# Two modulated mixer layers, then moba, ffn, mla and ffn

A Trainium2 kernel in Tile, and a series of changes to it. Each change is traced through the code, then its result is given.

The kernel runs `first_layer` twice, with adaptive modulation from `c2`, recurrent steps, attention and gated branches, and then `moba`, `ffn`, `mla` and a second `ffn` over 256 tokens held in `h`. Large projections split each operand into a high and a low F32R part, and `mm3` sums three products per block in a PSUM bank. PSUM is shared through the tags "acc", "sc", "tr" and "pv" with two banks each, and SBUF pools hold weights, constants and per-layer tiles under tags with fixed slot counts. The strings in `PLAN` fix the order in which the steps of a layer are traced. Tile derives the semaphores from the accesses, while `after` and `row` add edges that pin the issue order of chosen matmuls and loads.

## The inputs

The reference program's inputs, by name, type and shape:

~~~text
x: float32 [1, 256, 1024]
c: float32 [1, 1024]
ctx: float32 [1, 256, 1024]
c_ctx: float32 [1024]
w_ada: float32 [2, 1024, 3072]
b_ada: float32 [2, 3072]
g_norm: float32 [2, 1024]
w_in: float32 [2, 1024, 3344]
w_s: float32 [2, 4, 128, 128]
b_s: float32 [2, 4, 128]
g_q: float32 [2, 64]
g_k: float32 [2, 64]
b_gates: float32 [2, 16]
g_head: float32 [2, 256]
w_out: float32 [2, 1024, 1024]
g_final: float32 [1024]
norm_mix_2: float32 [2, 1024]
norm_ffn_2: float32 [2, 1024]
norm_final_2: float32 [1024]
a_w_qkv_2: float32 [1, 1024, 3072]
a_w_o_2: float32 [1, 1024, 1024]
b_w_in_2: float32 [1, 1024, 672]
b_q_norm_2: float32 [1, 384]
b_w_uq_2: float32 [1, 384, 1536]
b_kv_norm_2: float32 [1, 256]
b_w_ukv_2: float32 [1, 256, 2048]
b_w_o_2: float32 [1, 1024, 1024]
c_w_qkv_2: float32 [0, 1024, 9216]
c_w_o_2: float32 [0, 1024, 1024]
d_w_qkv_2: float32 [0, 1024, 3072]
d_w_o_2: float32 [0, 1024, 1024]
ffn_w_gate_2: float32 [2, 1024, 2816]
ffn_conv_w_2: float32 [2, 3, 2816]
ffn_conv_b_2: float32 [2, 2816]
ffn_w_up_2: float32 [2, 1024, 2816]
ffn_w_down_2: float32 [2, 2816, 1024]
~~~

## The kernel

This version passes the check below. Parts that the changes do not touch are left out, as marked.

~~~python
import math
from contextlib import ExitStack
import numpy as np
import concourse.bass as bass
import concourse.tile as tile
from concourse import mybir
from concourse._compat import with_exitstack
F32 = mybir.dt.float32
F32R = mybir.dt.float32r
AF = mybir.ActivationFunctionType
OP = mybir.AluOpType
AX = mybir.AxisListType
D = 1024
KT = 8
DFF = 2816
NF = 22
EPS = 1e-6
NEG = -1e30
SZ = [256, 256, 256, 512, 128, 128, 512, 256, 256, 256, 256, 256, 16]
OFF = np.concatenate([[0], np.cumsum(SZ)]).astype(int)
(AU, AV, AZ, BQ, BK, BV, BZ, CQ, CK, CV, CO, CZ, CG) = [int(o) for o in OFF[:-1]]
def _cols(*spans):
    return np.concatenate([np.arange(a, a + n) for a, n in spans])
GATE_ORDER = np.array([0, 1, 2, 3, 8, 9, 10, 11, 4, 5, 6, 7, 12, 13, 14, 15])
T_CHUNKS = [
# ... lines 26 to 30 left out
ADA_TILES = np.concatenate([[8 + 2 * q, 9 + 2 * q, 2 * q, 2 * q + 1] for q in range(4)] + [range(16, 24)])
FP_COLS = _cols((CO, 128), (CZ, 128), (CO + 128, 128), (CZ + 128, 128),
                (AU, 128), (AZ, 128), (AU + 128, 128), (AZ + 128, 128), (BZ, 512))
PLAN = {
    "start": "s d0 b l0 d1 w0 l1 d2 t0 l2 d3 w1 t1 l3 d4 t2 l4 d5 w2 t3 l5 d6 t4 l6 d7 w3 t5 l7 t6 t7",
    0: "a20 a21 a22 a23 a30 d04 k a31 g20 d05 a32 a33 a00 g21 a01 s g30 a02 q r00 r01 g31 a03 r11 r10 g00 g01 d12 "
        "r20 d11 g40 r21 a10 a11 n3 n2 g10 r31 r30 m0 g50 a12 g51 g41 a13 m1 g11 b3 y0 y1 b1 n0 n1 c2 c1 c0 c3 b0 "
        "b2 y4 y3 y2 y6 d10 y7 y5",
    1: "q a00 a01 k s g00 g50 r01 r00 g01 a02 r11 a03 r10 r21 r31 g20 g21 g10 g11 r20 m0 r30 g30 a10 g51 n0 a11 "
        "g31 g40 n1 a12 a13 m1 c1 g41 y1 b1 y0 b0 c0 y5 y4 y7 y3 y6 y2",
    "moba": "p0 p1 p2 h0 h1 p3 h3 h2 x h4 h5 h9 h8 h6 p4 h7 p5 v0 h11 | h10 o0 v1 h13 v2 h12 o2 o1 h14 h15 v3 o3",
    "mla": "q0 k0 k2 k3 k4 k1 k5 k6 h2 q1 q2 h3 k7 u0 h0 h4 h1 q3 v0 h7 h9 h10 h14 h13 h5 h8 h11 u1 o0 h12 v2 h6 v1 "
        "o2 o1 h15 v3 o3",
}
POOL_LO = {}
FWD = [2, 3, 0, 1]
BWD = [3, 2, 1, 0]
@with_exitstack
def tile_two_blocks(ctx: ExitStack, tc: tile.TileContext, A, out, dbg=None):
    nc = tc.nc
    V, S, G, PE = nc.vector, nc.scalar, nc.gpsimd, nc.tensor
    dbg = dbg or {}
    def tap(name, ap):
        if name in dbg:
            nc.sync.dma_start(dbg[name], ap)
    wpool = ctx.enter_context(tc.tile_pool(name="w", bufs=1))
    psum = ctx.enter_context(tc.tile_pool(name="psum", bufs=2, space=bass.MemoryType.PSUM))
    def bank(tag):
        return psum.tile([128, 512], F32, name=tag)
    base = ctx.enter_context(tc.tile_pool(name="base", bufs=1))
    first = ExitStack()
    consts = base
    def const(name):
        ap = A[name]
        t = consts.tile(list(ap.shape), F32, name="c_" + name)
        nc.sync.dma_start(t, ap)
        return t
    consts1 = first.enter_context(tc.tile_pool(name="consts1", bufs=1, side="right", reuse_waits="tile"))
    last_mm, last_tr, last_load = [None], [None], [None]
    def after(ins):
        return tc.issue_after(ins) if ins else ExitStack()
    def mm(o, lhsT, rhs, start=True, stop=True):
        last_mm[0] = PE.matmul(o, lhsT, rhs, start=start, stop=stop).ins
    last_row = {}
    def row(products, kind=None):
        for i, p in enumerate(products):
            with after(last_mm[0] if i else last_row.get(kind)):
                mm(*p)
        last_row[kind] = last_mm[0] if kind else None
    def load(t, src):
        last_load[0] = nc.sync.dma_start(t, src).ins
    def mm3(o, terms):
        n = len(terms)
        for i, (sh, sl, mh, ml) in enumerate(terms):
            mm(o, sh, mh, i == 0, False)
            mm(o, sl, mh, False, False)
            mm(o, sh, ml, False, i == n - 1)
    def stream(pieces, ncol, tiles, sh, sl, tags):
        ps = {t: bank(tag) for t, tag in zip(tiles, tags)}
        for i, w in enumerate(pieces):
            for t in tiles:
                stream_on(ps[t], i, w, ncol, t, sh, sl)
        return ps
# ... lines 94 to 102 left out
    def split(hi, lo, src, lo_eng=None):
        S.copy(hi, src)
        (lo_eng or V).tensor_tensor(lo, src, hi.bitcast(F32), op=OP.subtract)
    def w_load(src):
        st = wpool.tile([128, src.shape[-1]], F32, name="st", bufs=4)
        load(st, src)
        return st
    def w_split(st, on_pool):
        hi = wpool.tile(list(st.shape), F32R, name="wh", bufs=5)
        lo = wpool.tile(list(st.shape), F32R, name="wl", bufs=5)
        split(hi, lo, st, G if on_pool else V)
        return hi, lo
    def fetch(src, pieces, key=None):
        r, a = [], 0
        for i, p in enumerate(pieces):
            r.append(w_split(w_load(src[:, a:a + p]), str(i) in POOL_LO.get(key, "")))
            a += p
        assert a == src.shape[-1]
        return r
    x0 = consts1.tile([128, KT, 512], F32, name="xres")
# ... lines 123 to 125 left out
    def transpose(o, i):
        last_tr[0] = PE.transpose(o, i, ident[:i.shape[0], :i.shape[0]]).ins
    def col_bcast(o, col):
        transpose(o, col.to_broadcast([128, 128]))
    ones = consts.tile([128, 128], F32, name="ones")
    G.memset(ones, 1.0)
    nhalf = consts.tile([128, 16], F32, name="nhalf")
    G.memset(nhalf, -0.5)
    msk0 = consts.tile([128, 2, 128], F32, name="c_masks")
    consts = consts1
    def rsqrt_into(dst, ss, mean_scale, eps, tmp):
        n = dst.shape[-1]
        V.tensor_scalar(tmp, ss, mean_scale, eps, op0=OP.mult, op1=OP.add)
        G.tensor_tensor(dst, tmp, nhalf[:, :n], op=OP.pow)
    def xtile():
        return consts.tile([128, KT, 512], F32, name="xres")
    mods = {}
    def ada_mm(ps, i, st):
        h, i = divmod(i, 2)
        for u in range(4):
            r = slice(u * 32, u * 32 + 32)
            w = st[u // 2][:, u % 2 * 256:u % 2 * 256 + 256] if type(st) is list else st[:, u * 256:(u + 1) * 256]
            mm(ps[r, h * 256:(h + 1) * 256], s32[:, 4 * i + u, :], w, i == 0, i == 1)
    def ada_rows(l, j, ps):
        mod, gm = mods[l]
        rows = consts.tile([128, 512], F32, name="adarows", bufs=1)
        S.copy(rows, ps)
        pt = bank("tr")
        for i in range(4):
            transpose(pt[:, i * 128:(i + 1) * 128], rows[:, i * 128:(i + 1) * 128])
        jj = slice(j * 4, j * 4 + 4)
        V.reduce_sum(mod[:, jj, :], pt.rearrange("p (i u r) -> p i r u", u=4, r=32)[:, :, 0:2, :], axis=AX.X)
        V.tensor_tensor(mod[:, jj, :], mod[:, jj, :], bada[:, l, jj].unsqueeze(2).to_broadcast([128, 4, 2]), op=OP.add)
        if j < 4:
            gs = slice(j * 2, j * 2 + 2)
            V.scalar_tensor_tensor(gm[:, gs, :], mod[:, j * 4:j * 4 + 2, :], 1.0,
                                   gnorm[:, l, gs].unsqueeze(2).to_broadcast([128, 2, 2]), op0=OP.add, op1=OP.mult)
    def ada_src(l, j, i):
        return A["w_ada"][j - 4 if l == 0 else 2 + j, :, i * 1024:(i + 1) * 1024]
    def ada(l, j):
        ps = bank("acc")
        for i in range(4):
            ada_mm(ps, i, w_load(ada_src(l, j, i)))
        ada_rows(l, j, ps)
    c2 = const("cvec")
    bada = const("b_ada")
    gnorm = const("g_norm")
    bada1 = consts.tile([128, 8], F32, name="bada1")
    G.tensor_scalar(bada1.rearrange("p (a b) -> p a b", b=2),
                    bada[:, 0, 0:16].rearrange("p (a b) -> p a b", b=4)[:, :, 0:2], 1.0, None, op0=OP.add)
    for l in range(2):
        mods[l] = (consts.tile([128, 24, 2], F32, name=f"mod{l}"), consts.tile([128, 8, 2], F32, name=f"gm{l}"))
    s32 = consts.tile([128, 8, 32], F32, name="s32")
    G.memset(s32, 0.0)
    with tc.tile_pool(name="ada", bufs=1, side="right", reuse_waits="tile") as sb:
        th = sb.tile([128, 8, 2], F32, name="sil_t")
        S.activation(th, c2, AF.Tanh, scale=0.5)
        V.scalar_tensor_tensor(th, th, 1.0, c2, op0=OP.add, op1=OP.mult)
        V.tensor_scalar(s32[:, :, 0:2], th, 0.5, None, op0=OP.mult)
    idle = bank("sc")
    for _ in range(34):
        mm(idle[:, 0:128], ones, ones)
    late = {}
    gsec = base.tile([128, 6, 8], F32, name="c_g_sec")
    def late_consts():
        nc.sync.dma_start(gsec, A["g_sec"])
        late["tri"] = const("tri")
        late["ropeq"] = const("rope_lat")
        late["bg"] = const("b_gates")
        late["gh"] = const("g_head")
        late["ends"] = const("ends")
        nc.sync.dma_start(msk0, A["masks"])
        mskp = consts.tile([128, 2, 128], F32, name="mskp")
        G.tensor_scalar(mskp[:, 0], msk0[:, 1], -1.0, None, op0=OP.mult)
        G.tensor_scalar(mskp[:, 1], msk0[:, 0], -1.0, None, op0=OP.mult)
        late["mskp"] = mskp
    class Squares:
        def __init__(self, n, sb, acc, sq, eps=EPS):
            self.n, self.sb, self.acc, self.sq, self.k, self.eps = n, sb, acc(), sq, 0, eps
            self.nt = n // 128
        def small(self, name):
            return self.sb.tile([128, self.nt], F32, name=name, bufs=2)
        def columns(self, acc, u):
            for t in range(self.nt):
                c = 2 * (u * self.nt + t)
                mm(self.ps[:, c:c + 2], acc[:, t * 128:(t + 1) * 128], ones[:, 0:2])
            return self.ps[:, 2 * u * self.nt:2 * (u + 1) * self.nt].rearrange("p (t u) -> p t u", u=2)[:, :, 0]
# ... lines 213 to 227 left out
        def mean(self, dst):
            V.scalar_tensor_tensor(dst, self.columns(self.last, 1), 1.0 / D, self.head, op0=OP.mult, op1=OP.add)
        def rstd(self, name):
            rc, m = self.small(name), self.small("sqm")
            self.m = m
            self.mean(m)
            G.tensor_tensor(rc, m, nhalf[:, :self.nt], op=OP.pow)
            return rc
    def inv_rows(rr, cols):
        n = cols.shape[-1]
        rr = rr[:, :n * 64].rearrange("p (a b) -> p a b", b=64)
        V.reciprocal(cols, cols)
        V.tensor_copy(rr, cols.unsqueeze(2).to_broadcast([128, n, 64]))
        pt = bank("tr")
        for p in range(n // 2):
            transpose(pt[:, p * 128:(p + 1) * 128], rr[:, 2 * p:2 * p + 2, :].rearrange("p a b -> p (a b)"))
        return pt[:, :n * 64]
    def bcast4(rc):
        pb = bank("tr")
        for t in range(4):
            col_bcast(pb[:, t * 128:(t + 1) * 128], rc[:, t:t + 1])
        return pb
    mod_rows = {}
    def first_layer(l, ncx, x, rc):
# ... lines 252 to 255 left out
        sb = es.enter_context(tc.tile_pool(name=f"L{l}", bufs=1, side="right", reuse_waits="tile"))
        T2 = lambda: sb.tile([128, 512], F32, name="t2", bufs=5)
        TG = lambda: sb.tile([128, ntok], F32, name="tg", bufs=3)
# ... lines 259 to 261 left out
        xnh = xy.tile([128, KT, 512], F32R, name="xyh")
        xnl = xy.tile([128, KT, 512], F32R, name="xyl")
# ... lines 264 to 275 left out
        gqk = sb.tile([128, 2, 2, 64], F32, name="c_g_qk")
        bsr = sb.tile([128, 2, 128], F32, name="c_b_s")
        ws = sb.tile([128, 4, 128], F32, name="c_w_s")
        def layer_consts():
            for t, n in ((gqk, "g_qk"), (bsr, "b_s"), (ws, "w_s")):
                nc.sync.dma_start(t, A[n][:, l])
        def fetch_t(ci):
            n = 2 * len(T_CHUNKS[ci])
            return fetch(A[f"w_in_t{ci}"][l], [n] * 4, f"t{l}{ci}")
        if l == 0:
            def ada_tiles(q):
                if q < 2:
                    return [wpool.tile([128, 1024], F32R, name=n, bufs=5).bitcast(F32) for n in ("wh", "wl") * 2]
                if q == 2:
                    return [sb.tile([128, 1024], F32R, name=n).bitcast(F32) for n in ("kh", "kl")] + \
                        [sb.tile([128, 1024], F32, name=n) for n in ("kx", "hsum")]
                t = sb.tile([128, 2, 1024], F32, name="qkT")
                return [t[:, 0], t[:, 1], sb.tile([128, 1024], F32R, name="qs", bufs=1).bitcast(F32),
                        sb.tile([128, 1024], F32, name="vn")]
            n1 = len(T_CHUNKS[1])
            wa, w1 = {}, []
            def load_a(k):
                if k % 2 == 0:
                    tiles = ada_tiles(k // 2)
                    wa[k], wa[k + 1] = tiles[:2], tiles[2:]
                for i, t in enumerate(wa[k]):
                    with after(last_load[0]):
                        load(t, A["w_ada0"][k, :, i * 1024:(i + 1) * 1024])
            def load_w(q):
                with after(last_load[0]):
                    w1.append(w_load(A["w_in_t1"][0, :, 2 * q * n1:2 * (q + 1) * n1]))
            for q in range(4):
                load_a(2 * q)
                load_w(q)
                load_a(2 * q + 1)
            with after(last_load[0]):
                late_consts()
                layer_consts()
            sq0 = Squares(512, consts, T2, T2)
            for k in range(KT):
                sq0.add(x[:, k, :])
            rb = TG()
            acc = {}
            pss1 = {}
            def st_d(k):
                ps = acc[k] = bank("acc")
                for i in range(2):
                    ada_mm(ps, i, wa[k][i])
            def st_s():
                acc["r"] = sq0.rstd("rcx")
            def st_b():
                pb = bcast4(acc["r"])
                S.copy(rb, pb)
            def st_l(k):
                rows = consts.tile([128, 512], F32, name="adarows", bufs=1)[:, :256]
                S.copy(rows, acc[k][:, :256])
                pt = bank("tr")
                for i in range(2):
                    transpose(pt[:, i * 128:(i + 1) * 128], rows[:, i * 128:(i + 1) * 128])
                ks = k + k // 2 * 2
                m = mod[:, ks:ks + 3:2, :]
                V.reduce_sum(m, pt[:, :256].rearrange("p (i u r) -> p i r u", u=4, r=32)[:, :, 0:2, :], axis=AX.X)
                V.tensor_scalar(gm[:, k, :], mod[:, ks, :], bada1[:, k:k + 1], gnorm[:, l, k:k + 1], op0=OP.add, op1=OP.mult)
                sh = mod[:, ks + 2, :]
                V.tensor_scalar(sh, sh, bada[:, l, ks + 2:ks + 3], None, op0=OP.add)
                u = T2()
                for i in (1, 0):
                    c = slice(i * 256, i * 256 + 256)
                    V.scalar_tensor_tensor(u[:, c], x[:, k, c], gm[:, k, i:i + 1], rb[:, c], op0=OP.mult, op1=OP.mult)
                    S.activation(xnh[:, k, c], u[:, c], AF.Identity, bias=sh[:, i:i + 1])
                    V.scalar_tensor_tensor(xnl[:, k, c], u[:, c], sh[:, i:i + 1], xnh[:, k, c].bitcast(F32),
                                           op0=OP.add, op1=OP.subtract)
            def st_w(q):
                w1[q] = w_split(w1[q], False)
            def st_t(k):
                hi, lo = w1[k // 2]
                c = slice(k % 2 * n1, k % 2 * n1 + n1)
                for i, t in enumerate(order):
                    if k == 0:
                        pss1[t] = bank(("pv", "pv", "sc", "sc")[i])
                    ts = slice(t * 128, t * 128 + 128)
                    mm(pss1[t], xnh[:, k, ts], hi[:, c], k == 0, False)
# ... lines 358 to 371 left out
        for i, nm in enumerate("qk"):
            t = sb.tile([128, 2, 2, 64], F32, name="tab" + nm)
# ... lines 374 to 376 left out
        def t_chunk(ci, w, tiles):
            return stream(w, len(T_CHUNKS[ci]), tiles, xnh, xnl, ["acc", "acc", "sc", "sc"])
        def t_pairs(ci, w, tiles):
            for i in range(0, len(tiles), 2):
                pss = stream(w, len(T_CHUNKS[ci]), tiles[i:i + 2], xnh, xnl, ["acc", "acc"])
                for t in tiles[i:i + 2]:
                    yield t, pss[t]
        kx = sb.tile([128, 4, 256], F32, name="kx")
        gts = sb.tile([128, 4, 16], F32, name="gts")
        va = sb.tile([128, 4, 4, 65], F32, name="va")
        G.memset(va[:, :, :, 64:65], 1.0)
        vb = sb.tile([128, 4, 2, 64], F32, name="vb")
        kh = sb.tile([128, 2, 512], F32R, name="kh")
        kl = sb.tile([128, 2, 512], F32R, name="kl")
        qkT = sb.tile([128, 4, 4, 128], F32, name="qkT")
        vn = sb.tile([128, ntile, 256], F32, name="vn")
        QT = {}
        rq = sb.tile([128, 4, 8], F32, name="rq")
# ... lines 395 to 406 left out
        for t in order:
# ... lines 408 to 413 left out
            ss = sb.tile([128, 2], F32, name="ssk", bufs=2)
            V.reduce_sum(ss, sq[:, :128].rearrange("p (h d) -> p h d", d=64), axis=AX.X)
            tm = sb.tile([128, 2], F32, name="tmk", bufs=2)
            rk = sb.tile([128, 2], F32, name="rk", bufs=2)
# ... lines 418 to 420 left out
            k2 = sb.tile([128, 2, 2, 64], F32, name="k2", bufs=2)
# ... lines 422 to 432 left out
        for t in oorder:
# ... lines 434 to 437 left out
            ss = sb.tile([128, 8], F32, name="ssq", bufs=2)
            V.reduce_sum(ss, sq.rearrange("p (h d) -> p h d", d=64), axis=AX.X)
            tm = sb.tile([128, 8], F32, name="tmq", bufs=2)
# ... lines 441 to 452 left out
            QT[t] = sb.tile([128, 512], F32, name="qo", bufs=ntile)
            S.copy(QT[t], pt)
        def chunk_k():
            for t, ps in t_pairs(0, fetch_t(0), order):
                S.activation(kx[:, t, :], ps[:, 0:256], AF.Copy, scale=0.125)
                V.tensor_tensor(gts[:, t, :], ps[:, 256:272], bg[:, l, :], op=OP.add)
                pt = bank("tr")
                for p in range(2):
                    transpose(pt[:, p * 128:(p + 1) * 128], kx[:, t, p * 128:(p + 1) * 128])
                S.copy(qkT[:, t, 2:4, :], pt[:, 0:256].rearrange("p (a b) -> p a b", b=128))
        b = sb.tile([128, 2, 4, 4], F32, name="bcum")
        R = sb.tile([128, 2, 4, 4], F32, name="R")
        Mc = sb.tile([128, 2, 4, 4], F32, name="Mc")
        ex = sb.tile([128, 4, 2, 4, 4], F32, name="ex")
        def gate_stats():
            li = sb.tile([128, 4, 8], F32, name="li")
            V.tensor_copy(li, gts[:, :, 0:8])
            f = gts[:, :, 8:16]
            nf = sb.tile([128, 4, 8], F32, name="nf")
            V.scalar_tensor_tensor(nf, f, -1.0, f, op0=OP.mult, op1=OP.min)
            ef = sb.tile([128, 4, 8], F32, name="ef")
            S.activation(ef, nf, AF.Exp)
            S.activation(ef, ef, AF.Ln, bias=1.0)
            lf = sb.tile([128, 4, 8], F32, name="lf")
# ... lines 477 to 483 left out
            bend = sb.tile([128, 4, 8], F32, name="bend")
# ... lines 485 to 488 left out
            for d in range(2):
# ... lines 490 to 495 left out
                Mr = sb.tile([4, 512], F32, name=f"Mr{d}")
                be = sb.tile([4, 8], F32, name=f"be{d}")
                V.tensor_copy(be, pe_[0:4, 0:8])
                mrow = sb.tile([4, 8], F32, name=f"mrow{d}")
# ... lines 500 to 516 left out
            Me = sb.tile([128, 2, 4, 4], F32, name="Me")
            V.tensor_copy(Me, pe2[:, 0:32].rearrange("p (d c h) -> p d c h", d=2, h=4))
            mp = sb.tile([128, 2, 4, 4], F32, name="mp")
# ... lines 520 to 529 left out
        def chunk_q():
            for t, ps in t_pairs(2, fetch_t(2), oorder):
# ... lines 532 to 542 left out
                mu = sb.tile([128, 4], F32, name="mu", bufs=2)
# ... lines 544 to 547 left out
                va_ = sb.tile([128, 4], F32, name="va_", bufs=2)
                V.reduce_sum(va_, u[:, 256:512].rearrange("p (h d) -> p h d", d=64), axis=AX.X)
                tm = sb.tile([128, 4], F32, name="tmv", bufs=2)
                rs = sb.tile([128, 4], F32, name="rsv", bufs=2)
# ... lines 552 to 555 left out
        def f_block(w):
            ps = bank("acc")
            hi, lo = w
            mm3(ps[:, :ntok], [(hi[:, k * 128:(k + 1) * 128], lo[:, k * 128:(k + 1) * 128],
                                xnh[:, k, :ntok], xnl[:, k, :ntok]) for k in range(KT)])
            return ps[:, :ntok]
        def silu2(dst, ps):
            th = TG()[:, :ntok]
            S.activation(th, ps, AF.Tanh, scale=0.5)
            V.scalar_tensor_tensor(dst, th, 1.0, ps, op0=OP.add, op1=OP.mult)
        gh4 = sb.tile([128, 2], F32, name="gh4")
        G.tensor_scalar(gh4, gh[:, l, :], 0.25, None, op0=OP.mult)
        hsum = sb.tile([128, ntile, 256], F32, name="hsum")
        Cst = [[sb.tile([128, 130], F32, name=f"C{d}{p}") for p in range(2)] for d in range(2)]
# ... lines 570 to 574 left out
        def scores(c):
            ps = [bank("sc"), bank("sc")]
            row([(ps[q][:, p * 128:(p + 1) * 128], qkT[q * 64:q * 64 + 64, c, 2 + p, :], qkT[q * 64:q * 64 + 64, c, p, :])
                 for p in range(2) for q in (1, 0)], "scores")
            return ps
        HP = [0, 2, 1, 3]
        def rstep(i, d):
            c = (FWD if d == 0 else BWD)[i]
            emit = ncx or c < 2
            if emit:
# ... lines 585 to 601 left out
                n3 = sb.tile([128, 4, 65], F32, name="n3", bufs=2)
# ... lines 603 to 611 left out
                den = sb.tile([128, 4], F32, name="den", bufs=2)
# ... lines 613 to 624 left out
            if i < 3:
                wv = sb.tile([128, 4, 65], F32, name="wv", bufs=2)
# ... lines 627 to 640 left out
        def head_norm(c):
# ... lines 642 to 644 left out
            ss = sb.tile([128, 4], F32, name="ssh", bufs=2)
            V.reduce_sum(ss, sq.rearrange("p (h d) -> p h d", d=64), axis=AX.X)
            tm = sb.tile([128, 4], F32, name="tmh", bufs=2)
            rs = sb.tile([128, 4], F32, name="rsh", bufs=2)
            rsqrt_into(rs, ss, 1.0 / 64, EPS, tm)
            V.tensor_tensor(h3, h3, rs.unsqueeze(2).to_broadcast([128, 4, 64]), op=OP.mult)
        def y_c(c):
            pt = bank("tr")
            for p in range(2):
                transpose(pt[:, p * 128:(p + 1) * 128], hsum[:, c, p * 128:(p + 1) * 128])
            for p in range(2):
                gg = gate[:, 6 + p, c * 128:(c + 1) * 128]
                V.scalar_tensor_tensor(gg, pt[:, p * 128:(p + 1) * 128], gh4[:, p:p + 1], gg, op0=OP.mult, op1=OP.mult)
        obs, att = {}, {}
        def attend(t, i):
            keys = slice(0, 512) if t < 2 else slice(256, 512)
            ktl = [0, 1, 2, 3] if t < 2 else [2, 3]
            nk = 128 * len(ktl)
            j, p = divmod(i, 2)
            if i == 0:
                qs = sb.tile([128, 2, 512], F32R, name="qs", bufs=1 if ncx else 2)
                for u in range(2):
                    own, oth = slice(u * 64, u * 64 + 64), slice(64 - u * 64, 128 - u * 64)
                    S.copy(qs[own, u, :], QT[t][own, :])
                    V.tensor_tensor(qs[oth, u, :], QT[t][own, :], qs[own, u, :].bitcast(F32), op=OP.subtract)
                obs[t] = sb.tile([128, 512], F32, name="qo", bufs=ntile)
                att[t] = qs, sb.tile([128, 8], F32, name="dn", bufs=2), {}
            qs, dn, po = att[t]
            if p == 0:
                po[j] = bank("pv")
            PT = []
            for u in range(2):
                h = 2 * i + u
                c = slice(i * 128, (i + 1) * 128)
                ps = bank("sc")
                mm(ps[:, :nk], qs[:, u, c], kh[:, j, keys], True, False)
                mm(ps[:, :nk], qs[:, u, c], kl[:, j, keys], False, True)
                nb = sb.tile([128, 1], F32, name="nb", bufs=4)
                V.reduce_max(nb, ps[:, :nk], axis=AX.X, negate=True)
                P = sb.tile([128, 512], F32, name="P", bufs=2)
                S.activation(P[:, :nk], ps[:, :nk], AF.Exp, bias=nb, accum_out=dn[:, h:h + 1])
                pt = bank("tr")
                for k in range(len(ktl)):
                    transpose(pt[:, k * 128:(k + 1) * 128], P[:, k * 128:(k + 1) * 128])
                PT.append(sb.tile([128, 512], F32, name="PT", bufs=3))
                S.copy(PT[u][:, :nk], pt[:, :nk])
            row([(po[j][u * 64:u * 64 + 64, p * 128:(p + 1) * 128], vb[:, kt, j, :], PT[u][:, k * 128:(k + 1) * 128],
                  k == 0, k == len(ktl) - 1) for k, kt in enumerate(ktl) for u in (1, 0)])
            if p:
                oj = obs[t][:, j * 256:(j + 1) * 256]
                S.copy(oj, inv_rows(T2(), dn[:, j * 4:j * 4 + 4]))
                V.tensor_tensor(oj, po[j][:, :256], oj, op=OP.mult)
        def y_b(t):
            gg = gate[:, 2:6, t * 128:(t + 1) * 128]
            V.scalar_tensor_tensor(gg, obs[t].rearrange("p (a b) -> p a b", b=128), 0.5, gg, op0=OP.mult, op1=OP.mult)
# ... lines 700 to 719 left out
        def g_mlp(p):
            ps = bank("sc")
            row([(ps[q * 64:q * 64 + 64, c * 128:(c + 1) * 128], vn[:, c, (2 * p + q) * 64:(2 * p + q + 1) * 64],
                  ws[:, 2 * p + q, :]) for c in range(ntile) for q in range(2)])
# ... lines 724 to 728 left out
        def y_split(k):
            if not y:
                wo.append(fetch(A["w_out"][l, 0], [1024, 1024], f"w{l}0"))
                y.extend(xy.tile([128, KT, 512], F32R, name=n) for n in ("xyh", "xyl"))
            split(y[0][:, k, :ntok], y[1][:, k, :ntok], gate[:, k, :])
            korder.append(k)
# ... lines 735 to 743 left out
        else:
            gsq = consts.tile([128, 8, 2], F32, name="gsq")
            G.memset(gsq[:, :, 0], 1.0)
            G.tensor_tensor(gsq[:, :, 1], gsec[:, 0], gsec[:, 0], op=OP.mult)
            epst = consts.tile([128, 2], F32, name="epst")
# ... lines 749 to 751 left out
            g01 = consts.tile([128, 8], F32, name="g01")
            G.tensor_tensor(g01, gsec[:, 0], gsec[:, 1], op=OP.mult)
            hh, hl = yh[:, :, 256:512], yl[:, :, 256:512]
        if ncx:
            gt = {4: ada_tiles(2), 5: ada_tiles(3), 3: []}
            for n, m in (("qo", ntile), ("PT", 3), ("P", 1)):
                gt[3] += [sb.tile([128, 512], F32, name=n, bufs=m if n != "P" else 2) for _ in range(m)]
# ... lines 759 to 764 left out
        for i in range(4):
            w = wo
            wo = fetch(A["w_out"][l, i + 1], [1024, 1024], f"w{l}{i + 1}") if i < 3 else None
            for q in range(2):
                fb = 2 * i + q
                hi, lo = w[q]
                ps = bank("acc")
                mm3(ps[:, :ntok], [(hi[:, k * 128:(k + 1) * 128], lo[:, k * 128:(k + 1) * 128],
                                    yh[:, k, :ntok], yl[:, k, :ntok]) for k in korder])
                if ncx:
                    xr = TG()
                    nc.sync.dma_start(xr, A["xc"][:, fb, :])
                else:
                    xr = x[:, fb, :]
                for j in range(ntok // 256):
                    s = slice(j * 256, j * 256 + 256)
                    V.scalar_tensor_tensor(xo[:, fb, s], ps[:, s], mod[:, 16 + fb, j:j + 1], xr[:, s],
                                           op0=OP.mult, op1=OP.add)
                if ncx:
                    sqs.add(xo[:, fb, :ntok])
                else:
                    xk, g = x[:, fb, :256], g01[:, fb:fb + 1]
                    S.activation(hh[:, fb, :], xk, AF.Copy, scale=g)
                    V.scalar_tensor_tensor(hl[:, fb, :], xk, g, hh[:, fb, :].bitcast(F32), op0=OP.mult, op1=OP.subtract)
                    sq = TG()
                    S.activation(sq, xk, AF.Square)
                    for t in range(2):
                        mm(psq[t][:, 0:2], sq[:, t * 128:(t + 1) * 128], gsq[:, fb, :], fb == 0, fb == KT - 1)
        if ncx:
            pa = {}
            def left_mm(j):
                pa[j] = bank(("acc", "acc", "sc")[j - 3])
                for i in range(4):
                    ada_mm(pa[j], i, gt[j][i])
            with after(last_mm[0]):
                left_mm(4)
            with after(last_mm[0]):
                rc = sqs.rstd("rcx")
            with after(last_mm[0]):
                left_mm(5)
            with after(last_mm[0]):
                rc = bcast4(rc)
            with after(last_tr[0]):
                left_mm(3)
            mod_rows.update({k: (lambda j=j: ada_rows(1, j, pa[j])) for k, j in ((1, 3), (3, 4), (5, 5))})
            es.close()
            return xo, rc
        q = consts.tile([128, 2, 2], F32, name="rq2")
        for t in range(2):
            V.scalar_tensor_tensor(q[:, t, :], psq[t][:, 0:2], 1.0 / D, epst, op0=OP.mult, op1=OP.add)
        V.scalar_tensor_tensor(q[:, :, 1], q[:, :, 0], EPS, q[:, :, 1], op0=OP.mult, op1=OP.add)
        rr = consts.tile([128, 2, 2], F32, name="rr2c")
# ... lines 817 to 819 left out
    negs = consts.tile([4, 128], F32, name="negs")
    V.memset(negs, NEG)
    def gelu2(dst, ps, tmp):
        S.activation(tmp, ps, AF.Square, scale=math.sqrt(0.044715 * math.sqrt(2 / math.pi)))
        V.scalar_tensor_tensor(tmp, tmp, math.sqrt(2 / math.pi), ps, op0=OP.add, op1=OP.mult)
        S.activation(tmp, tmp, AF.Tanh)
        V.scalar_tensor_tensor(dst, tmp, 1.0, ps, op0=OP.add, op1=OP.mult)
    xy = first.enter_context(tc.tile_pool(name="xy", bufs=1, side="right", reuse_waits="tile"))
    x, rc = first_layer(0, True, x0, None)
    tap("x1", x)
    rc0, hh1, hl1, rc = first_layer(1, False, x, rc)
    tap("x2", x)
    consts = ctx.enter_context(tc.tile_pool(name="consts2", bufs=1, reuse_waits="tile"))
# ... lines 833 to 836 left out
    h = consts.tile([128, KT, 256], F32, name="hres")
    cmask = consts.tile([128, 256], F32, name="cmask")
# ... lines 839 to 841 left out
    class Norm:
        def __init__(self, gi):
            self.gi = gi
            self.sq = Squares(256, hp, lambda: hp.tile([128, 256], F32, name="nacc"),
                              lambda: hp.tile([128, 256], F32, name="nsq", bufs=2))
            if gi < 5:
                self.hh = hp.tile([128, KT, 256], F32R, name="hh", bufs=1)
                self.hl = hp.tile([128, KT, 256], F32R, name="hl", bufs=1)
            else:
                self.hg = hp.tile([128, KT, 256], F32, name="hg", bufs=1)
# ... lines 852 to 860 left out
        def rstd(self):
            return self.sq.rstd("nrc")
    def rows_of(sb, rc, name="nrb"):
        pb = bank("tr")
        for t in range(2):
            col_bcast(pb[:, t * 128:(t + 1) * 128], rc[:, t:t + 1])
        rb = sb.tile([128, 256], F32, name=name, bufs=1)
        S.copy(rb, pb[:, :256])
        return rb
    def scores_of(qT, kT, *heads):
        ps = [bank("sc") for _ in heads]
        hp_ = list(zip(heads, ps))
        row([(p[:, 0:128], qT(hd, 0), kT(hd, 0, 128)) for hd, p in hp_[::-1]] +
            [(p[:, 128:384], qT(hd, 1), kT(hd, 0, 256)) for hd, p in hp_[::-1]], "heads")
        return dict(hp_)
    def weights_of(sb, ps, hd, dn, scale, bufs):
        d0 = hd // 2 * 4 + hd % 2
        sm = sb.tile([128, 384], F32, name="sm", bufs=2)
        nb = sb.tile([128, 2], F32, name="nb2", bufs=3)
        V.tensor_tensor_reduce(out=sm[:, 0:128], in0=ps[:, 0:128], in1=cmask[:, 128:256], op0=OP.add,
                               op1=OP.min, scale=-scale, scalar=3e38, accum_out=nb[:, 0:1])
        V.tensor_tensor_reduce(out=sm[:, 128:384], in0=ps[:, 128:384], in1=cmask, op0=OP.add,
                               op1=OP.min, scale=-scale, scalar=3e38, accum_out=nb[:, 1:2])
        S.activation(sm[:, 0:128], sm[:, 0:128], AF.Exp, scale=-1.0, bias=nb[:, 0:1], accum_out=dn[:, d0:d0 + 1])
        S.activation(sm[:, 128:384], sm[:, 128:384], AF.Exp, scale=-1.0, bias=nb[:, 1:2], accum_out=dn[:, d0 + 2:d0 + 3])
        pt = bank("tr")
        for i in range(3):
            transpose(pt[:, i * 128:(i + 1) * 128], sm[:, i * 128:(i + 1) * 128])
        PT = sb.tile([128, 384], F32, name="PT2", bufs=bufs)
        if hd % 2:
            V.tensor_copy(PT, pt[:, :384])
        else:
            S.copy(PT, pt[:, :384])
        return PT
    def values_of(PTs, va, g0):
        po = bank("pv")
        come = [hd for hd in PTs if g0 <= hd < g0 + 4]
        for p in sorted(range(2), key=lambda p: max(come.index(g0 + 2 * p + u) for u in range(2))):
            us = sorted(range(2), key=lambda u: -come.index(g0 + 2 * p + u))
            row([(po[u * 64:u * 64 + 64, p * 256 + t * 128:p * 256 + (t + 1) * 128], va[:, kt, g0 + 2 * p + u, :],
                  PTs[g0 + 2 * p + u][:, i * 128:(i + 1) * 128], kt == 0, kt == t)
                 for t, kt, i in ((0, 0, 0), (1, 0, 1), (1, 1, 2)) for u in us])
        return po
    def out_heads(sb, po, dn, oh, ol, g):
        pt = inv_rows(sb.tile([128, 512], F32, name="rr2", bufs=1), dn[:, 8 * g:8 * g + 8])
        o = sb.tile([128, 2, 256], F32, name="ov", bufs=2)
        of = o.rearrange("p a b -> p (a b)")
        S.copy(of, pt)
        V.tensor_tensor(of, po, of, op=OP.mult)
        split(oh[:, 2 * g:2 * g + 2, :], ol[:, 2 * g:2 * g + 2, :], o)
    def w_o_proj(name, src, oh, ol, first, nrm):
        w = first
        for i in range(4):
            nxt = fetch(src[i + 1], [1024, 1024], f"{name}{i + 1}") if i < 3 else None
            for q in range(2):
                fb = 2 * i + q
                hi, lo = w[q]
                ps = bank("acc")
                mm3(ps[:, :256], [(hi[:, k * 128:(k + 1) * 128], lo[:, k * 128:(k + 1) * 128],
                                   oh[:, k, :], ol[:, k, :]) for k in range(KT)])
# ... lines 921 to 923 left out
    def moba(hh, hl, rc):
        es = ExitStack()
        sb = es.enter_context(tc.tile_pool(name="moba", bufs=1, reuse_waits="tile"))
        tab = sb.tile([128, 2, 2, 64], F32, name="mtab")
        for t in range(2):
            V.tensor_scalar(tab[:, t], rope2[:, t], rc[:, t:t + 1], None, op0=OP.mult)
        va = sb.tile([128, 2, 16, 64], F32, name="mva")
        dn = sb.tile([128, 32], F32, name="mdn")
        QT = sb.tile([128, 8, 256], F32, name="mQT")
        KTt = sb.tile([128, 8, 256], F32, name="mKT")
        def fetch_q(i):
            return fetch(A["a_w_qkv"][i], [1024] * 4, f"q{i}")
        qT = lambda hd, t: QT[(hd % 2) * 64:(hd % 2) * 64 + 64, hd // 2, t * 128:(t + 1) * 128]
        kT = lambda hd, a, b_: KTt[(hd % 2) * 64:(hd % 2) * 64 + 64, hd // 2, a:b_]
        def project(i, w):
            kind, half = ((0, 0), (1, 0), (0, 1), (1, 1), (2, 0), (2, 1))[i]
            pss = stream(w, 512, [0, 1], hh, hl, ["sc", "sc"] if i == 1 else ["acc", "acc"])
            for t in range(2):
# ... lines 942 to 946 left out
                a = sb.tile([128, 8, 64], F32, name="ra", bufs=2)
                b = sb.tile([128, 8, 64], F32, name="rb", bufs=2)
# ... lines 949 to 961 left out
        def proj(i):
            project(i, w.pop(i))
            w[i + 2] = fetch_q(i + 2) if i < 4 else fetch(A["a_w_o"][0], [1024, 1024], "m0") if i == 4 else None
        def residual():
            rb0 = rows_of(sb, rc0)
            for k in range(KT):
                V.scalar_tensor_tensor(h[:, k, :], x[:, k, 0:256], gsec[:, 0, k:k + 1], rb0, op0=OP.mult, op1=OP.mult)
            tap("h0", h)
        def weights(hd):
            pair = hd & ~1
            if pair not in sc:
                sc.update(scores_of(qT, kT, pair, pair + 1))
            PTs[hd] = weights_of(sb, sc[hd], hd, dn, 0.125, 16)
        def values(g):
            ov[g] = values_of(PTs, va, 4 * g)
# ... lines 977 to 982 left out
        hp = ctx.enter_context(tc.tile_pool(name="hp", bufs=2, side="right", reuse_waits="tile"))
        sb2 = es.enter_context(tc.tile_pool(name="moba2", bufs=1, side="right", reuse_waits="tile"))
        oh = sb2.tile([128, 8, 256], F32R, name="moh")
        ol = sb2.tile([128, 8, 256], F32R, name="mol")
# ... lines 987 to 994 left out
    def mla(nrm):
        es = ExitStack()
        sb = es.enter_context(tc.tile_pool(name="mla", bufs=1, reuse_waits="tile"))
# ... lines 998 to 1001 left out
        cqT = [sb.tile([128, 3, 256], F32R, name=n) for n in ("cqh", "cql")]
        ckT = [sb.tile([128, 2, 256], F32R, name=n) for n in ("ckh", "ckl")]
        krT = sb.tile([32, 256], F32, name="krT")
        rq = sb.tile([128, 2], F32, name="lrq")
        rkv = sb.tile([128, 2], F32, name="lrkv")
        em = sb.tile([128, 2], F32, name="lr2")
        V.tensor_scalar(em, nrm.sq.m, EPS, None, op0=OP.mult)
        def lora_rstd(ps, n, t, dst):
            sq = sb.tile([128, 384], F32, name="lsq", bufs=1)
            ss = sb.tile([128, 2], F32, name="lss", bufs=2)
            S.activation(sq[:, :n], ps[:, :n], AF.Square, accum_out=ss[:, 0:1])
            rsqrt_into(dst, ss[:, 0:1], 1.0 / n, em[:, t:t + 1], ss[:, 1:2])
# ... lines 1014 to 1016 left out
        for t in range(2):
            ps = pss[t]
            lora_rstd(ps, 256, t, rkv[:, t:t + 1])
            cc = sb.tile([128, 384], F32, name="lcc", bufs=2)
            S.copy(cc[:, 0:256], ps[:, 0:256])
            k1 = sb.tile([128, 32], F32, name="lk1", bufs=2)
            k2 = sb.tile([128, 32], F32, name="lk2", bufs=2)
# ... lines 1024 to 1037 left out
        for t in range(2):
            ts = slice(t * 128, t * 128 + 128)
            ck = sb.tile([128, 2, 128], F32, name="lck", bufs=2)
# ... lines 1041 to 1045 left out
        for t in range(2):
            ps = pss[t]
            lora_rstd(ps, 384, t, rq[:, t:t + 1])
            cc = sb.tile([128, 384], F32, name="lcc", bufs=2)
# ... lines 1050 to 1058 left out
        K96 = sb.tile([96, 16, 256], F32, name="K96")
# ... lines 1060 to 1073 left out
        tab = sb.tile([128, 2, 2, 32], F32, name="ltab")
        for t in range(2):
            V.tensor_scalar(tab[:, t], rope3[:, t], rq[:, t:t + 1], None, op0=OP.mult)
        Q96 = sb.tile([96, 16, 256], F32, name="Q96")
        oh = sb.tile([128, 8, 256], F32R, name="loh")
        ol = sb.tile([128, 8, 256], F32R, name="lol")
        qT = lambda hd, t: Q96[:, hd, t * 128:(t + 1) * 128]
        kT = lambda hd, a, b_: K96[:, hd, a:b_]
        va = sb.tile([128, 2, 16, 64], F32, name="lva")
        dn = sb.tile([128, 32], F32, name="ldn")
# ... lines 1084 to 1091 left out
        def queries(i):
            for t in range(2):
# ... lines 1094 to 1097 left out
                qc = sb.tile([128, 4, 96], F32, name="qc", bufs=2)
                S.activation(qc[:, :, 0:64], p3[:, :, 0:64], AF.Copy, scale=rq[:, t:t + 1])
                q2 = sb.tile([128, 4, 32], F32, name="q2", bufs=2)
# ... lines 1101 to 1119 left out
        def weights(hd):
            PTs[hd] = weights_of(sb, scores_of(qT, kT, hd)[hd], hd, dn, scale, 12)
        def value_heads(g):
            ov[g] = values_of(PTs, va, 4 * g)
# ... lines 1124 to 1132 left out
    def ffn(l, nrm):
        es = ExitStack()
        sb = es.enter_context(tc.tile_pool(name=f"ffn{l}", bufs=1, reuse_waits="tile"))
        w = fetch(A["w_gu"][l, 0], [1024, 1024])
        hh, hl, rc = nrm.hh, nrm.hl, nrm.rstd()
        rb = rows_of(sb, rc)
        ah = sb.tile([128, NF, 256], F32R, name="ah")
        al = sb.tile([128, NF, 256], F32R, name="al")
        def fetch_d(fb):
            a = A["w_dn"][l, fb]
            return fetch(a[:, :2048], [1024, 1024]) + fetch(a[:, 2048:], [768])
        for f in range(NF):
            nxt = fetch(A["w_gu"][l, f + 1], [1024, 1024]) if f < NF - 1 else fetch_d(0)
            ps = []
            for q in range(2):
                hi, lo = w[q]
                p = bank("acc" if q == 0 else "sc")
                mm3(p[:, :256], [(hi[:, k * 128:(k + 1) * 128], lo[:, k * 128:(k + 1) * 128],
                                  hh[:, k, :], hl[:, k, :]) for k in range(KT)])
                ps.append(p)
            w = nxt
            gn = sb.tile([128, 258], F32, name="gn", bufs=3)
            G.memset(gn[:, 0:2], 0.0)
            V.tensor_tensor(gn[:, 2:258], ps[0][:, :256], rb, op=OP.mult)
            c = lambda j: cw[:, l, f, j:j + 1]
            t0 = sb.tile([128, 256], F32, name="t0", bufs=3)
            S.activation(t0, gn[:, 2:258], AF.Identity, scale=c(2), bias=c(3))
            V.scalar_tensor_tensor(t0, gn[:, 1:257], c(1), t0, op0=OP.mult, op1=OP.add)
            V.scalar_tensor_tensor(t0, gn[:, 0:256], c(0), t0, op0=OP.mult, op1=OP.add)
            S.activation(t0, t0, AF.Gelu)
            ur = sb.tile([128, 256], F32, name="ur", bufs=3)
            V.tensor_tensor(ur, ps[1][:, :256], rb, op=OP.mult)
            G.tensor_tensor(t0, t0, ur, op=OP.mult)
            split(ah[:, f, :], al[:, f, :], t0)
        nn = Norm(2 if l == 0 else 5)
        for fb in range(8):
            nxt = fetch_d(fb + 1) if fb < 7 else None
            p = bank("acc")
            terms = []
            for f in range(NF):
                hi, lo = w[f // 8]
                c0 = (f % 8) * 128
                terms.append((hi[:, c0:c0 + 128], lo[:, c0:c0 + 128], ah[:, f, :], al[:, f, :]))
            mm3(p[:, :256], terms)
            V.tensor_tensor(h[:, fb, :], p[:, :256], h[:, fb, :], op=OP.add)
            nn.add(fb)
            w = nxt
        es.close()
        return nn
    nrm = moba(hh1, hl1, rc)
    tap("h1", h)
    nrm = ffn(0, nrm)
    tap("h2", h)
    nrm = mla(nrm)
    tap("h3", h)
    nrm = ffn(1, nrm)
    hg = nrm.hg
    rc = nrm.rstd()
    pb = bank("tr")
    for t in range(2):
        col_bcast(pb[:, t * 128:(t + 1) * 128], rc[:, t:t + 1])
    rb = hp.tile([128, 256], F32, name="nacc")
    S.copy(rb, pb[:, :256])
    for k0, k1, e, r in ((5, 7, G, rb), (0, 2, V, pb[:, :256]), (2, 4, V, pb[:, :256]), (7, 8, G, rb), (4, 5, V, pb[:, :256])):
        for k in range(k0, k1):
            e.tensor_tensor(hg[:, k, :], hg[:, k, :], r, op=OP.mult)
        nc.sync.dma_start(out[:, k0:k1, :], hg[:, k0:k1, :])
def _fp(a):
    return a.reshape(-1, 128, a.shape[-1]).transpose(1, 0, 2)
def _kpack(w):
    k, n = w.shape
    return w.reshape(k // 128, 128, n).transpose(1, 0, 2).reshape(128, -1)
def _blocks(w, bw=128):
    n = w.shape[1]
    return np.stack([_kpack(w[:, i:i + bw]) for i in range(0, n, bw)])
def _pairs(b):
    return b.reshape(b.shape[0] // 2, 2, 128, -1).transpose(0, 2, 1, 3).reshape(b.shape[0] // 2, 128, -1)
# ... lines 1210 to 1224 left out
    def tab(cos, sin):
        t = np.stack([cos, sin], 1).astype(f)
        return t.reshape(2, 128, 2, -1).transpose(1, 0, 2, 3)
# ... lines 1228 to 1278 left out
def kernel(**inputs):
# ... lines 1280 to 1283 left out
    aps = {n: nc.dram_tensor(n, a.shape, mybir.dt.from_np(a.dtype), kind="ExternalInput").ap()
           for n, a in arrays.items()}
    out = nc.dram_tensor("out_0_dram", (128, 8, 256), F32, kind="ExternalOutput").ap()
# ... lines 1287 to 1292 left out
~~~

## The check

Each version is built for the chip and then run in the instruction-level simulator with its race detector on. The run must end, and the outputs must be finite and agree with the reference within bounds. A version can fail by a data race (a PSUM bank conflict among them), a semaphore race, a deadlock, NaN or inf, wrong values, a read of memory that it has not written, or a refusal by the build. The simulator fills memory that was never written with NaN and refuses most reads of bytes that still belong to an earlier tile. Tile gives a tile its slot at its first write; tiles of one tag take their slots in the order in which the code first writes them, while other ready work may be reordered; a deadlock over slots is found when the kernel is built.

## Change 1, to the kernel above

~~~diff
--- before.py
+++ after.py
@@ -141,32 +141,39 @@
         return consts.tile([128, KT, 512], F32, name="xres")
     mods = {}
     def ada_mm(ps, i, st):
-        h, i = divmod(i, 2)
+        row(ada_products(ps, 0, i, st, i == 0, i == 1))
+    def ada_products(ps, g, i, st, start, stop):
+        r = []
         for u in range(4):
-            r = slice(u * 32, u * 32 + 32)
             w = st[u // 2][:, u % 2 * 256:u % 2 * 256 + 256] if type(st) is list else st[:, u * 256:(u + 1) * 256]
-            mm(ps[r, h * 256:(h + 1) * 256], s32[:, 4 * i + u, :], w, i == 0, i == 1)
-    def ada_rows(l, j, ps):
+            r.append((ps[u * 32:u * 32 + 32, 0:256], s32[:, 4 * i + u, 10 - 2 * g:42 - 2 * g], w, start, stop))
+        return r
+    def ada_rows(l, js, ps):
         mod, gm = mods[l]
-        rows = consts.tile([128, 512], F32, name="adarows", bufs=1)
-        S.copy(rows, ps)
+        rows = consts.tile([128, 256], F32, name="adarows", bufs=1)
+        S.copy(rows, ps[:, :256])
         pt = bank("tr")
-        for i in range(4):
+        n = 2 * len(js)
+        mj = mod[:, js[0] * 4:js[-1] * 4 + 4, :]
+        for i in range(2):
             transpose(pt[:, i * 128:(i + 1) * 128], rows[:, i * 128:(i + 1) * 128])
-        jj = slice(j * 4, j * 4 + 4)
-        V.reduce_sum(mod[:, jj, :], pt.rearrange("p (i u r) -> p i r u", u=4, r=32)[:, :, 0:2, :], axis=AX.X)
-        V.tensor_tensor(mod[:, jj, :], mod[:, jj, :], bada[:, l, jj].unsqueeze(2).to_broadcast([128, 4, 2]), op=OP.add)
-        if j < 4:
-            gs = slice(j * 2, j * 2 + 2)
-            V.scalar_tensor_tensor(gm[:, gs, :], mod[:, j * 4:j * 4 + 2, :], 1.0,
-                                   gnorm[:, l, gs].unsqueeze(2).to_broadcast([128, 2, 2]), op0=OP.add, op1=OP.mult)
+        for i in range(2):
+            V.reduce_sum(mj.rearrange("p (g i) r -> p g i r", i=2)[:, :, i, :],
+                         pt[:, i * 128:(i + 1) * 128].rearrange("p (u g r) -> p g r u", u=4, r=2)[:, 0:n], axis=AX.X)
+        V.tensor_tensor(mj, mj, bada[:, l, js[0] * 4:js[-1] * 4 + 4].unsqueeze(2).to_broadcast([128, 2 * n, 2]), op=OP.add)
+        for j in js:
+            if j < 4:
+                gs = slice(j * 2, j * 2 + 2)
+                V.scalar_tensor_tensor(gm[:, gs, :], mod[:, j * 4:j * 4 + 2, :], 1.0,
+                                       gnorm[:, l, gs].unsqueeze(2).to_broadcast([128, 2, 2]), op0=OP.add, op1=OP.mult)
     def ada_src(l, j, i):
         return A["w_ada"][j - 4 if l == 0 else 2 + j, :, i * 1024:(i + 1) * 1024]
     def ada(l, j):
         ps = bank("acc")
-        for i in range(4):
-            ada_mm(ps, i, w_load(ada_src(l, j, i)))
-        ada_rows(l, j, ps)
+        for i in (0, 2):
+            a, b = [w_load(ada_src(l, j, i + u)) for u in range(2)]
+            row(ada_products(ps, i // 2, 1, b, i == 0, False) + ada_products(ps, i // 2, 0, a, False, i == 2))
+        ada_rows(l, [j], ps)
     c2 = const("cvec")
     bada = const("b_ada")
     gnorm = const("g_norm")
@@ -175,13 +182,13 @@
                     bada[:, 0, 0:16].rearrange("p (a b) -> p a b", b=4)[:, :, 0:2], 1.0, None, op0=OP.add)
     for l in range(2):
         mods[l] = (consts.tile([128, 24, 2], F32, name=f"mod{l}"), consts.tile([128, 8, 2], F32, name=f"gm{l}"))
-    s32 = consts.tile([128, 8, 32], F32, name="s32")
+    s32 = consts.tile([128, 8, 42], F32, name="s32")
     G.memset(s32, 0.0)
     with tc.tile_pool(name="ada", bufs=1, side="right", reuse_waits="tile") as sb:
         th = sb.tile([128, 8, 2], F32, name="sil_t")
         S.activation(th, c2, AF.Tanh, scale=0.5)
         V.scalar_tensor_tensor(th, th, 1.0, c2, op0=OP.add, op1=OP.mult)
-        V.tensor_scalar(s32[:, :, 0:2], th, 0.5, None, op0=OP.mult)
+        V.tensor_scalar(s32[:, :, 10:12], th, 0.5, None, op0=OP.mult)
     idle = bank("sc")
     for _ in range(34):
         mm(idle[:, 0:128], ones, ones)
@@ -327,7 +334,7 @@
                 pb = bcast4(acc["r"])
                 S.copy(rb, pb)
             def st_l(k):
-                rows = consts.tile([128, 512], F32, name="adarows", bufs=1)[:, :256]
+                rows = consts.tile([128, 256], F32, name="adarows", bufs=1)
                 S.copy(rows, acc[k][:, :256])
                 pt = bank("tr")
                 for i in range(2):
@@ -791,11 +798,10 @@
                     for t in range(2):
                         mm(psq[t][:, 0:2], sq[:, t * 128:(t + 1) * 128], gsq[:, fb, :], fb == 0, fb == KT - 1)
         if ncx:
-            pa = {}
+            pa = bank("acc")
             def left_mm(j):
-                pa[j] = bank(("acc", "acc", "sc")[j - 3])
                 for i in range(4):
-                    ada_mm(pa[j], i, gt[j][i])
+                    row(ada_products(pa, 2 * (j - 3) + i // 2, i % 2, gt[j][i], j == 4 and i == 0, j == 3 and i == 3))
             with after(last_mm[0]):
                 left_mm(4)
             with after(last_mm[0]):
@@ -806,7 +812,7 @@
                 rc = bcast4(rc)
             with after(last_tr[0]):
                 left_mm(3)
-            mod_rows.update({k: (lambda j=j: ada_rows(1, j, pa[j])) for k, j in ((1, 3), (3, 4), (5, 5))})
+            mod_rows.update({1: lambda: ada_rows(1, [3, 4, 5], pa)})
             es.close()
             return xo, rc
         q = consts.tile([128, 2, 2], F32, name="rq2")
@@ -1188,15 +1194,16 @@
     nrm = ffn(1, nrm)
     hg = nrm.hg
     rc = nrm.rstd()
-    pb = bank("tr")
-    for t in range(2):
-        col_bcast(pb[:, t * 128:(t + 1) * 128], rc[:, t:t + 1])
+    pbs = [bank("tr"), bank("tr")]
+    for pb in pbs:
+        for t in range(2):
+            col_bcast(pb[:, t * 128:(t + 1) * 128], rc[:, t:t + 1])
     rb = hp.tile([128, 256], F32, name="nacc")
-    S.copy(rb, pb[:, :256])
-    for k0, k1, e, r in ((5, 7, G, rb), (0, 2, V, pb[:, :256]), (2, 4, V, pb[:, :256]), (7, 8, G, rb), (4, 5, V, pb[:, :256])):
+    S.copy(rb, pbs[1][:, :256])
+    for k0, k1, e, q in ((0, 3, V, nc.sync), (6, 7, G, nc.scalar), (3, 5, V, nc.sync), (5, 6, V, nc.sync), (7, 8, G, nc.scalar)):
         for k in range(k0, k1):
-            e.tensor_tensor(hg[:, k, :], hg[:, k, :], r, op=OP.mult)
-        nc.sync.dma_start(out[:, k0:k1, :], hg[:, k0:k1, :])
+            e.tensor_tensor(hg[:, k, :], hg[:, k, :], rb if e is G else pbs[0][:, :256], op=OP.mult)
+        q.dma_start(out[:, k0:k1, :], hg[:, k0:k1, :])
 def _fp(a):
     return a.reshape(-1, 128, a.shape[-1]).transpose(1, 0, 2)
 def _kpack(w):
~~~

The change gathers the ada products of column groups into one half-width PSUM bank by sliding a window over a wider s32, merges the three deferred ada_rows calls into one, and reworks the final output scaling and stores. Two things are to be checked: whether each window of s32 puts its group in the rows ada_rows reads, and whether only the first products issued into pa carry start.

`ada_products` takes `s32[:, 4 * i + u, 10 - 2 * g:42 - 2 * g]`, 32 columns of a 42-column tile that `G.memset(s32, 0.0)` zeroes and V fills in columns 10 and 11. For g from 0 to 5 the windows run from 10:42 to 0:32, all inside the tile, and the filled columns stand at positions 2g and 2g + 1. Group g lands in rows u*32 + 2g and u*32 + 2g + 1, and its other 30 rows per quadrant get zeros. `ada_rows` reads through `"p (u g r) -> p g r u"` with r=2, which are those rows; `st_l` reads rows 0 and 1, where `ada_mm` puts g = 0.

`left_mm` is traced for j = 4, 5, 3, with start set by `j == 4 and i == 0`: four of 48 products. Those four write four different quadrants, each 32 rows by 256 columns. The PSUM page of the Trainium skill limits a start's clearing to the bank in the quadrants written, so none disturbs another. The other 44 overlap them, are ordered behind them by Tile, and add.

Verdict: it passes the check.

Result: the version passed the check.

## Change 2, to the kernel above

~~~diff
--- before.py
+++ after.py
@@ -669,9 +669,7 @@
                     V.tensor_tensor(qs[oth, u, :], QT[t][own, :], qs[own, u, :].bitcast(F32), op=OP.subtract)
                 obs[t] = sb.tile([128, 512], F32, name="qo", bufs=ntile)
                 att[t] = qs, sb.tile([128, 8], F32, name="dn", bufs=2), {}
-            qs, dn, po = att[t]
-            if p == 0:
-                po[j] = bank("pv")
+            qs, dn, PTs = att[t]
             PT = []
             for u in range(2):
                 h = 2 * i + u
@@ -686,14 +684,20 @@
                 pt = bank("tr")
                 for k in range(len(ktl)):
                     transpose(pt[:, k * 128:(k + 1) * 128], P[:, k * 128:(k + 1) * 128])
-                PT.append(sb.tile([128, 512], F32, name="PT", bufs=3))
+                PT.append(sb.tile([128, 512], F32, name="PT", bufs=3 if ncx else 6))
                 S.copy(PT[u][:, :nk], pt[:, :nk])
-            row([(po[j][u * 64:u * 64 + 64, p * 128:(p + 1) * 128], vb[:, kt, j, :], PT[u][:, k * 128:(k + 1) * 128],
-                  k == 0, k == len(ktl) - 1) for k, kt in enumerate(ktl) for u in (1, 0)])
+            PTs[p] = PT
+            if p == 0:
+                PTs["o"] = bank("pv") if ncx else None
+            if p or ncx:
+                po = PTs["o"] = PTs["o"] or bank("pv")
+                row([(po[u * 64:u * 64 + 64, q * 128:(q + 1) * 128], vb[:, kt, j, :], PTs[q][u][:, k * 128:(k + 1) * 128],
+                      k == 0, k == len(ktl) - 1)
+                     for q in ((p,) if ncx else (1, 0)) for k, kt in enumerate(ktl) for u in (1, 0)])
             if p:
                 oj = obs[t][:, j * 256:(j + 1) * 256]
                 S.copy(oj, inv_rows(T2(), dn[:, j * 4:j * 4 + 4]))
-                V.tensor_tensor(oj, po[j][:, :256], oj, op=OP.mult)
+                V.tensor_tensor(oj, po[:, :256], oj, op=OP.mult)
         def y_b(t):
             gg = gate[:, 2:6, t * 128:(t + 1) * 128]
             V.scalar_tensor_tensor(gg, obs[t].rearrange("p (a b) -> p a b", b=128), 0.5, gg, op0=OP.mult, op1=OP.mult)
~~~

In the layer without ncx, the change holds back the value products of attend until both halves of a pair are ready, then issues them in one row, with six PT slots. Two things are to be checked: whether the PT slots keep all four tiles of a pair until that row reads them, and whether each start=True in po comes only after earlier groups in its quadrants are complete.

Each `attend(t, i)` writes two "PT" tiles, one per u. Without `ncx` there are `6` slots, and the pair i = 2j, 2j + 1 needs four, kept in `PTs[0]` and `PTs[1]` until the row traced when p is 1. `PLAN[1]` lists a00 a01, a02 a03, a10 a11, a12 a13, so pairs never interleave. After one pair the next takes the two unused slots, and its third tile reuses a slot whose only matmul readers are in the earlier pair's row, already traced. No tile is overwritten early and no circle of waits arises. With `ncx` the row still runs at once over `(p,)`, with three slots.

The held row runs q = 1 for all four key tiles, then q = 0, and `row` chains each product behind the one before. Starts for u = 1 and u = 0 touch partitions 64:128 and 0:64, which are separate quadrants. When q = 0 starts, the sums of q = 1 in columns 128:256 have their last product. The PSUM page of the Trainium skill says a start clears bits, not data, so they survive until V reads `po[:, :256]`.

Verdict: it passes the check.

Result: the version passed the check.

## Change 3, to the kernel above

~~~diff
--- before.py
+++ after.py
@@ -895,11 +895,11 @@
     def values_of(PTs, va, g0):
         po = bank("pv")
         come = [hd for hd in PTs if g0 <= hd < g0 + 4]
-        for p in sorted(range(2), key=lambda p: max(come.index(g0 + 2 * p + u) for u in range(2))):
-            us = sorted(range(2), key=lambda u: -come.index(g0 + 2 * p + u))
-            row([(po[u * 64:u * 64 + 64, p * 256 + t * 128:p * 256 + (t + 1) * 128], va[:, kt, g0 + 2 * p + u, :],
-                  PTs[g0 + 2 * p + u][:, i * 128:(i + 1) * 128], kt == 0, kt == t)
-                 for t, kt, i in ((0, 0, 0), (1, 0, 1), (1, 1, 2)) for u in us])
+        us = {p: sorted(range(2), key=lambda u: -come.index(g0 + 2 * p + u)) for p in range(2)}
+        row([(po[u * 64:u * 64 + 64, p * 256 + t * 128:p * 256 + (t + 1) * 128], va[:, kt, g0 + 2 * p + u, :],
+              PTs[g0 + 2 * p + u][:, i * 128:(i + 1) * 128], kt == 0, kt == t)
+             for p in sorted(us, key=lambda p: -come.index(g0 + 2 * p + us[p][0]))
+             for t, kt, i in ((0, 0, 0), (1, 0, 1), (1, 1, 2)) for u in us[p]])
         return po
     def out_heads(sb, po, dn, oh, ol, g):
         pt = inv_rows(sb.tile([128, 512], F32, name="rr2", bufs=1), dn[:, 8 * g:8 * g + 8])
~~~

The change issues all value products of a head group in values_of as one row, beginning with the pair whose last head came latest, instead of one row per pair. Two things are to be checked: whether the second pair's start=True in po falls only after the first pair's sums are complete, and whether no head this row waits for needs a PT2 slot that only this row frees.

For each pair the products run over `((0, 0, 0), (1, 0, 1), (1, 1, 2))`, with start at `kt == 0` and stop at `kt == t`, and both u follow each entry. The two u write partitions 0:64 and 64:128, so neither start reaches the other's quadrants. `row` chains all twelve products with `after(last_mm[0] if i else last_row.get(kind))`. The second pair's first start is therefore seventh, behind both closing products of the first pair. The PSUM page of the Trainium skill says a start clears bits and leaves data, and the finished columns receive no further product.

In `moba`, `weights_of` gets 16 "PT2" slots for 16 heads, so no slot is reused. In `mla` there are 12, and `PLAN` orders the heads 2 3 0 4 1 before v0, then 7 9 10 14 13 5 8 11 12 6 15. The row of v0 reads tiles 1, 2, 3 and 5, none of which needs a freed slot. It returns four slots, and only tiles 13 to 16, heads 11, 12, 6 and 15, need one. Every later row thus gets its heads without waiting for itself.

Verdict: it passes the check.

Result: the version passed the check.

## Change 4, on top of change 1

~~~diff
--- before.py
+++ after.py
@@ -36,10 +36,10 @@
     0: "a20 a21 a22 a23 a30 d04 k a31 g20 d05 a32 a33 a00 g21 a01 s g30 a02 q r00 r01 g31 a03 r11 r10 g00 g01 d12 "
         "r20 d11 g40 r21 a10 a11 n3 n2 g10 r31 r30 m0 g50 a12 g51 g41 a13 m1 g11 b3 y0 y1 b1 n0 n1 c2 c1 c0 c3 b0 "
         "b2 y4 y3 y2 y6 d10 y7 y5",
-    1: "q a00 a01 k s g00 g50 r01 r00 g01 a02 r11 a03 r10 r21 r31 g20 g21 g10 g11 r20 m0 r30 g30 a10 g51 n0 a11 "
+    1: "q a00 a01 k s g00 g50 r01 r00 g01 a02 r11 a03 r10 r21 g20 g21 g10 g51 g11 r20 r31 m0 r30 g30 a10 n0 a11 "
         "g31 g40 n1 a12 a13 m1 c1 g41 y1 b1 y0 b0 c0 y5 y4 y7 y3 y6 y2",
-    "moba": "p0 p1 p2 h0 h1 p3 h3 h2 x h4 h5 h9 h8 h6 p4 h7 p5 v0 h11 | h10 o0 v1 h13 v2 h12 o2 o1 h14 h15 v3 o3",
-    "mla": "q0 k0 k2 k3 k4 k1 k5 k6 h2 q1 q2 h3 k7 u0 h0 h4 h1 q3 v0 h7 h9 h10 h14 h13 h5 h8 h11 u1 o0 h12 v2 h6 v1 "
+    "moba": "p0 p1 p2 h0 h1 p3 h3 h2 x h4 h5 h9 h8 h6 p4 h7 p5 v0 h11 | h10 o0 v1 h13 v2 o2 h12 o1 h14 h15 v3 o3",
+    "mla": "q0 k2 k3 k4 k1 k0 k5 k6 h2 q1 q2 h3 k7 u0 h0 h4 h1 q3 v0 h7 h9 h10 h14 h13 h5 h8 h11 u1 o0 h12 v2 h6 v1 "
         "o2 o1 h15 v3 o3",
 }
 POOL_LO = {}
@@ -188,7 +188,7 @@
         th = sb.tile([128, 8, 2], F32, name="sil_t")
         S.activation(th, c2, AF.Tanh, scale=0.5)
         V.scalar_tensor_tensor(th, th, 1.0, c2, op0=OP.add, op1=OP.mult)
-        V.tensor_scalar(s32[:, :, 10:12], th, 0.5, None, op0=OP.mult)
+        V.tensor_scalar(s32[:, :, 0:2], th, 0.5, None, op0=OP.mult)
     idle = bank("sc")
     for _ in range(34):
         mm(idle[:, 0:128], ones, ones)
~~~

The change moves several steps within the PLAN orders of layer 1, moba and mla, and writes the scaled activation into columns 0:2 of s32 instead of 10:12. Two things are to be checked: whether r20 and r31, which meet on chunk 0 of hsum, combine correctly there in their new order, and whether the windows ada_products takes of s32 place the activation in the rows read afterwards.

With `FWD = [2, 3, 0, 1]` and `BWD = [3, 2, 1, 0]`, r20 and r31 are both chunk 0. The new string keeps r10 before r20 and r21 before r31, so each direction still advances in step order, and n0 follows both. `PLAN[0]` already lists r20 before r31 and runs the same `rstep`; the version it starts from lists r31 first in layer 1. Both orders are thus in use on chunk 0, and the swap decides nothing.

`ada_products` still takes `s32[:, 4 * i + u, 10 - 2 * g:42 - 2 * g]`, and the activation now sits in columns 0 and 1. The window is 10:42 for g = 0, 8:40 for g = 1, and so on to 2:34 for g = 4: all zeros. `ada_mm` uses only g = 0 and `ada` only g = 0 and 1, so `st_l` and `ada_rows` sum zeros there and leave `mod` with at most the bias.

Only g = 5, window 0:32, holds the activation, at positions 0 and 1. In `pa` those products of j = 5 fill rows 0 and 1, which `ada_rows(1, [3, 4, 5], pa)` reads as the first group of j = 3. The modulation is lost or misplaced, and the output is finite but wrong.

Verdict: it gives wrong values.

Result: the version gave wrong values.

~~~text
output 0 (1, 256, 1024): relative error 1.406e+00 (under 2e-2 is asked for); farthest at (0, 6, 660): -10.80337905883789 for 10.170479774475098
~~~
